# A change to a kernel

A Trainium2 kernel in Tile. Each change is traced through the code before it is run; then its result is given, and at the end why.

## The inputs

From the reference program:

~~~python
D_MODEL = 1024
BATCH = 1
SEQ = 1024
DEPTH = 2
HEAD_DIM = 64
DIFF_HEADS = D_MODEL // (4 * HEAD_DIM)
FOX_HEADS = D_MODEL // (2 * HEAD_DIM)
DIFF_QK = DIFF_HEADS * 2 * HEAD_DIM
DIFF_V = DIFF_HEADS * 2 * HEAD_DIM
FOX_QK = FOX_HEADS * HEAD_DIM
FOX_V = FOX_HEADS * HEAD_DIM
ATTN_IN_SPLIT = (DIFF_QK, DIFF_QK, DIFF_V, FOX_QK, FOX_QK, FOX_V, FOX_HEADS)
ATTN_IN_WIDTH = sum(ATTN_IN_SPLIT)
ATTN_OUT_WIDTH = DIFF_V + FOX_V
Q_BLOCK = 128
FORGET_BIAS_INIT = 3.0
RNN_BLOCK_W = 128
RNN_WIDTH = (4 * D_MODEL // 3) // RNN_BLOCK_W * RNN_BLOCK_W
RNN_BLOCKS = RNN_WIDTH // RNN_BLOCK_W
CONV_WIDTH = 4
RG_C = 8.0
D_FF = 4 * D_MODEL
PLE_DIM = 256
N_ATTN_LAYERS = (DEPTH + 1) // 2
N_REC_LAYERS = DEPTH // 2
NORM_EPS = 1e-6
SUBLN_EPS = 1e-5
kernel_name = "hybrid_diff_fox_rglru_block"
~~~

The reference program's inputs, by name, type and shape:

~~~text
x: float32 [1, 1024, 1024]
p: float32 [2, 1, 1024, 256]
ln_mix_pre: float32 [2, 1024]
ln_mix_post: float32 [2, 1024]
ln_mlp_pre: float32 [2, 1024]
ln_mlp_post: float32 [2, 1024]
mlp_w_up: float32 [2, 1024, 4096]
mlp_w_down: float32 [2, 4096, 1024]
ple_w_proj: float32 [2, 256, 1024]
ple_norm: float32 [2, 1024]
ple_w_gate: float32 [2, 1024, 1024]
attn_w_in: float32 [1, 1024, 3080]
attn_b_forget: float32 [1, 8]
attn_w_out: float32 [1, 1024, 1024]
diff_lambda_q1: float32 [1, 64]
diff_lambda_k1: float32 [1, 64]
diff_lambda_q2: float32 [1, 64]
diff_lambda_k2: float32 [1, 64]
diff_subln: float32 [1, 128]
rec_w_in: float32 [1, 1024, 2560]
rec_conv_w: float32 [1, 4, 1280]
rec_conv_b: float32 [1, 1280]
rec_wx: float32 [1, 10, 128, 128]
rec_bx: float32 [1, 1280]
rec_wa: float32 [1, 10, 128, 128]
rec_ba: float32 [1, 1280]
rec_a_param: float32 [1, 1280]
rec_w_out: float32 [1, 1280, 1024]
~~~

## The kernel

This version passes the check below. Parts that the changes do not touch are left out, as marked.

~~~python
import math
from contextlib import ExitStack
import concourse.bass as bass
import concourse.tile as tile
from concourse import bass_utils, mybir
from concourse.masks import make_identity
from concourse._compat import with_exitstack
F32 = mybir.dt.float32
F32R = mybir.dt.float32r
BF16 = mybir.dt.bfloat16
AF = mybir.ActivationFunctionType
ALU = mybir.AluOpType
PSUM = bass.MemoryType.PSUM
DRAM = bass.MemoryType.DRAM
P = 128
S = 1024
D = 1024
NT = S // P
KB = D // P
HD = 64
DH = 4
FH = 8
PD = 256
FF = 4096
RW = 1280
RB = RW // P
EPS = 1e-6
SUB_EPS = 1e-5
LAM_INIT = 0.8 - 0.6 * math.exp(-0.3 * 0)
NEG = -1.0e30
BIG = 3.0e38
WE = 1056
@with_exitstack
def tile_hybrid_trunk(
    ctx: ExitStack,
    tc: tile.TileContext,
    x, p, ln_mix_pre, ln_mix_post, ln_mlp_pre, ln_mlp_post, mlp_w_up, mlp_w_down,
    ple_w_proj, ple_norm, ple_w_gate, attn_w_in, attn_b_forget, attn_w_out,
    diff_lambda_q1, diff_lambda_k1, diff_lambda_q2, diff_lambda_k2, diff_subln,
    rec_w_in, rec_conv_w, rec_conv_b, rec_wx, rec_bx, rec_wa, rec_ba,
# ... lines 41 to 43 left out
):
    nc = tc.nc
    def f32(ap):
        return ap.bitcast(F32)
    const = ctx.enter_context(tc.tile_pool(name="const", bufs=1))
    dram = ctx.enter_context(tc.tile_pool(name="dram", bufs=1, space=DRAM))
    upool = ctx.enter_context(tc.tile_pool(name="upool", bufs=1))
    wpool = ctx.enter_context(tc.tile_pool(name="wpool", bufs=3))
    rpool = ctx.enter_context(tc.tile_pool(name="rpool", bufs=4))
    ps = ctx.enter_context(tc.tile_pool(name="ps", bufs=2, space=PSUM))
    ident = const.tile([P, P], F32, name="ident")
    make_identity(nc, ident)
    nhalf = const.tile([P, 1], F32, name="nhalf")
    nc.vector.memset(nhalf, -0.5)
    one1 = const.tile([P, 1], F32, name="one1")
    nc.vector.memset(one1, 1.0)
    def row_tile():
        return rpool.tile([P, D], F32, name="row")
    u_h = [upool.tile([P, KB, 512], F32R, name=f"uh{t}") for t in range(2)]
    u_l = [upool.tile([P, KB, 512], F32R, name=f"ul{t}") for t in range(2)]
    hD = [dram.tile([P, D], F32, name=f"hD{t}") for t in range(NT)]
    eD = [[dram.tile([P, D], F32, name=f"eD{l}_{t}") for t in range(NT)] for l in range(2)]
    def bank(tag):
        return ps.tile([P, 512], F32, name=tag, bufs=2 if tag == "tp" else 1)
    turn_ = [0]
    def any_bank():
        turn_[0] += 1
        return bank(("mm", "tp", "av", "tp")[turn_[0] % 4])
    def split(dst_h, dst_l, src):
        nc.scalar.copy(out=dst_h, in_=src)
        nc.vector.tensor_tensor(out=dst_l, in0=src, in1=f32(dst_h), op=ALU.subtract)
# ... lines 75 to 77 left out
    wcount = [0]
    def stage(src, a, n):
        raw = wpool.tile([P, WE], F32, name="wraw", bufs=2)
        pool, tag, nb = wslots[wcount[0] % len(wslots)]
        wcount[0] += 1
        wh = pool.tile([P, WE], F32R, name=tag + "h", bufs=nb)
        wl = pool.tile([P, WE], F32R, name=tag + "l", bufs=nb)
# ... lines 85 to 90 left out
        return w
    def stage_k(wap, k0, nk, c0, ncol):
        src = wap[k0 * P:(k0 + nk) * P, c0:c0 + ncol].rearrange("(k q) c -> q k c", q=P)
        return stage(src, nk, ncol)
    def stage_row(wap, r0):
        return stage_k(wap, r0, 1, 0, D)
    def mm3(dst, lh, ll, rh, rl, start, stop):
        nc.tensor.matmul(dst, lh, rh, start=start, stop=False)
        nc.tensor.matmul(dst, lh, rl, start=False, stop=False)
        nc.tensor.matmul(dst, ll, rh, start=False, stop=stop)
    def feat_group(dst, w, th):
        for kb in range(KB):
            mm3(dst, w.h[:, kb, :], w.l[:, kb, :], u_h[th][:, kb, :], u_l[th][:, kb, :],
                kb == 0, kb == KB - 1)
    def tok_group(dst, tb, pick, kbs=range(KB), lhs=None):
        th, j = divmod(tb, 4)
        sl = slice(j * P, (j + 1) * P)
        for kb in kbs:
            if lhs is None:
                lh, ll = u_h[th][:, kb, sl], u_l[th][:, kb, sl]
            else:
                lh, ll = lhs(kb, th, sl)
            rh, rl = pick(kb)
            mm3(dst, lh, ll, rh, rl, kb == kbs[0], kb == kbs[-1])
    def rms(small, junk, src, n=D, eps=EPS, scale=1.0):
        ss = small.tile([P, 1], F32, name="ss", bufs=4)
        nc.scalar.activation(out=junk, in_=src, func=AF.Square, scale=scale, accum_out=ss)
        ms = small.tile([P, 1], F32, name="ms", bufs=4)
        nc.gpsimd.tensor_scalar(out=ms, in0=ss, scalar1=1.0 / n, scalar2=eps,
                                op0=ALU.mult, op1=ALU.add)
        rs = small.tile([P, 1], F32, name="rs", bufs=4)
        nc.gpsimd.tensor_tensor(out=rs, in0=ms, in1=nhalf, op=ALU.pow)
        return rs
    def scale_gain(dst, src, rs, g):
        nc.vector.scalar_tensor_tensor(out=dst, in0=src, scalar=rs, in1=g,
                                       op0=ALU.mult, op1=ALU.mult)
    def to_u(tb, n):
        th, j = divmod(tb, 4)
        for hf in range(2):
            tp = any_bank()
            for q in range(4):
                kb = hf * 4 + q
                nc.tensor.transpose(tp[:, q * P:(q + 1) * P], n[:, kb * P:(kb + 1) * P], ident)
            dh = u_h[th][:, hf * 4:(hf + 1) * 4, j * P:(j + 1) * P]
            dl = u_l[th][:, hf * 4:(hf + 1) * 4, j * P:(j + 1) * P]
            split(dh, dl, tp.rearrange("p (k t) -> p k t", t=P))
    pend = []
    def to_u_later(tb, n):
        pend.append((tb, n))
    def need_u(tbs):
        todo = [q for q in pend if q[0] in tbs]
        pend[:] = [q for q in pend if q[0] not in tbs]
        for tb, n in todo:
            to_u(tb, n)
    def drain(keep):
        need_u([q[0] for q in pend[:max(0, len(pend) - keep)]])
    def bcast_row(dst, row):
        nc.sync.dma_start(out=dst, in_=row.broadcast_to(list(dst.shape)))
    def log_sigmoid(dst, z, work):
        shp = list(z.shape)
        def t(n):
            return work.tile(shp, F32, name=f"ls_{n}")
        az, e, d, t1, t2, acc = t("az"), t("e"), t("d"), t("t1"), t("t2"), t("acc")
# ... lines 154 to 166 left out
    cols = const.tile([P, 81], F32, name="cols")
    lsp = const.tile([P, RB], F32, name="lsp")
    nlsp = const.tile([P, RB], F32, name="nlsp")
    bfg = const.tile([P, FH], F32, name="bfg")
    neglam = const.tile([P, 1], F32, name="neglam")
    CW, CB, BX, BA, AP_, SUB = 0, 40, 50, 60, 70, 80
    rows = const.tile([81, P], F32, name="rows")
    def load_small():
        nc.sync.dma_start(out=rows[0:40, :], in_=rec_conv_w[0].rearrange("j (n q) -> (j n) q", q=P))
        for off, ap in ((CB, rec_conv_b), (BX, rec_bx), (BA, rec_ba), (AP_, rec_a_param)):
            nc.sync.dma_start(out=rows[off:off + RB, :], in_=ap[0].rearrange("(n q) -> n q", q=P))
        nc.sync.dma_start(out=rows[80:81, :], in_=diff_subln)
        bcast_row(bfg, attn_b_forget)
    def setup_small(work):
        tp = bank("tp")
        nc.tensor.transpose(tp[:, 0:81], rows, ident[0:81, 0:81])
        nc.scalar.copy(out=cols, in_=tp[:, 0:81])
        log_sigmoid(lsp, cols[:, AP_:AP_ + RB], work)
        nc.vector.tensor_scalar(out=lsp, in0=lsp, scalar1=8.0, scalar2=None, op0=ALU.mult)
        nc.vector.tensor_scalar(out=nlsp, in0=lsp, scalar1=-1.0, scalar2=None, op0=ALU.mult)
        nc.vector.tensor_scalar(out=cols[:, SUB:SUB + 1], in0=cols[:, SUB:SUB + 1],
                                scalar1=1.0 - LAM_INIT, scalar2=None, op0=ALU.mult)
        tmp = work.tile([P, 512], F32, name="st", bufs=2)
        lv = tmp[:, 0:4 * HD].rearrange("p (a d) -> p a d", d=HD)
        for i, ap in enumerate((diff_lambda_q1, diff_lambda_k1, diff_lambda_q2, diff_lambda_k2)):
            bcast_row(lv[:, i, :], ap)
        pr = tmp[:, 256:256 + HD]
        ls = tmp[:, 384:386]
        for i in range(2):
            nc.vector.tensor_tensor_reduce(out=pr, in0=lv[:, 2 * i, :], in1=lv[:, 2 * i + 1, :],
                                           scale=1.0, scalar=0.0, op0=ALU.mult, op1=ALU.add,
                                           accum_out=ls[:, i:i + 1])
        nc.scalar.activation(out=ls, in_=ls, func=AF.Exp)
        nc.vector.tensor_tensor(out=neglam, in0=ls[:, 1:2], in1=ls[:, 0:1], op=ALU.subtract)
        nc.vector.tensor_scalar(out=neglam, in0=neglam, scalar1=-LAM_INIT, scalar2=None, op0=ALU.add)
    def ple_setup(layer, work, pt_tag=("pt", 2), ph_tag="pth_", pl_tag="ptl_", hl_bufs=2):
        wt, g_ = [], []
        def one(tb):
            if not wt:
                raw = wpool.tile([P, WE], F32, name="wraw", bufs=2)
                g_.append(raw[:, 0:D])
                bcast_row(g_[0], ple_norm[layer:layer + 1, :])
                wt.extend(stage_row(ple_w_proj[layer], r) for r in range(2))
            pt = work.tile([P, PD], F32, name=pt_tag[0], bufs=pt_tag[1])
            nc.sync.dma_start(out=pt, in_=p[layer, 0, tb * P:(tb + 1) * P, :])
            tp = bank("tp")
            for q in range(2):
                nc.tensor.transpose(tp[:, q * P:(q + 1) * P], pt[:, q * P:(q + 1) * P], ident)
            ph = work.tile([P, PD], F32R, name=ph_tag, bufs=hl_bufs)
            pl = work.tile([P, PD], F32R, name=pl_tag, bufs=hl_bufs)
            split(ph, pl, tp[:, 0:PD])
            acc = ps.tile([P, D], F32, name="sc")
            for nh in range(2):
                cs = slice(nh * 512, (nh + 1) * 512)
                for k in range(2):
                    ks = slice(k * P, (k + 1) * P)
                    mm3(acc[:, cs], ph[:, ks], pl[:, ks], wt[k].h[:, 0, cs], wt[k].l[:, 0, cs],
                        k == 0, k == 1)
            e = row_tile()
            rs = rms(work, e, acc)
            scale_gain(e, acc, rs, g_[0])
            nc.sync.dma_start(out=eD[layer][tb], in_=e)
        return one
    def mixer_attention(woD):
        qD = [dram.tile([P, S], F32, name=f"qD{b}") for b in range(8)]
        kD = [dram.tile([P, S], F32, name=f"kD{b}") for b in range(8)]
        vD = [dram.tile([S, 256], F32, name=f"vD{b}") for b in range(4)]
        oD = [dram.tile([P, S], F32, name=f"oD{b}") for b in range(8)]
        offs = [P * (q * (q + 1)) // 2 for q in range(NT + 1)]
        frD = dram.tile([FH, offs[NT]], F32, name="frD")
        w_in = attn_w_in[0]
        with ExitStack() as cx:
            at = cx.enter_context(tc.tile_pool(name="at", bufs=1))
            zt = at.tile([P, NT, FH], F32, name="zt")
            upfront = [True]
            def feat_tile(c0, dst, scale):
                ws = []
                def group(th):
                    if not ws:
                        ws.append(stage_k(w_in, 0, KB, c0, P))
                    acc = any_bank() if upfront[0] else bank("mm")
                    need_u(range(th * 4, th * 4 + 4))
                    feat_group(acc, ws[0], th)
                    st = at.tile([P, 512], F32, name="st", bufs=2)
                    nc.scalar.mul(out=st, in_=acc, mul=scale)
                    nc.sync.dma_start(out=dst[:, th * 512:(th + 1) * 512], in_=st)
                return [lambda th=th: group(th) for th in range(2)]
            def tok_chunk(c0, dst, extra=0):
                n = 256 + extra
                ws = []
                def group(tb):
                    if not ws:
                        ws.extend(stage_k(w_in, 4 * i, 4, c0, n) for i in range(2))
                    acc = any_bank() if upfront[0] else bank("mm")
                    need_u([tb])
                    tok_group(acc[:, 0:n], tb,
                              lambda kb: (ws[kb // 4].h[:, kb % 4, :], ws[kb // 4].l[:, kb % 4, :]))
                    st = at.tile([P, 512], F32, name="st", bufs=2)
                    nc.scalar.copy(out=st[:, 0:256], in_=acc[:, 0:256])
                    nc.sync.dma_start(out=dst[tb * P:(tb + 1) * P, :], in_=st[:, 0:256])
                    if extra:
                        nc.vector.tensor_tensor(out=zt[:, tb, :], in0=acc[:, 256:n], in1=bfg, op=ALU.add)
                return [lambda tb=tb: group(tb) for tb in range(NT)]
            def load_dup(src, m):
                d = row_tile()
                for hf in range(2):
                    nc.sync.dma_start(out=d[hf * HD:(hf + 1) * HD, :], in_=src[m * HD:(m + 1) * HD, :])
                return d
            def load_map(blk, m):
                kd = load_dup(kD[blk], m)
                kh = at.tile([P, S], F32R, name="kh", bufs=3)
                kl = at.tile([P, S], F32R, name="kl", bufs=3)
                nc.scalar.copy(out=kh, in_=kd)
                nc.gpsimd.tensor_tensor(out=kl, in0=kd, in1=f32(kh), op=ALU.subtract)
                qd = load_dup(qD[blk], m)
                qs = at.tile([P, S], F32R, name="qs", bufs=3)
                nc.scalar.copy(out=qs, in_=qd)
                nc.gpsimd.tensor_tensor(out=qs[HD:P, :], in0=qd[HD:P, :], in1=f32(qs[HD:P, :]),
                                        op=ALU.subtract)
                return kh, kl, qs
            def load_v(c, c0):
                vr = row_tile().rearrange("q (k e) -> q k e", e=P)
                nc.sync.dma_start(out=vr, in_=vD[c].rearrange("(k q) e -> q k e", q=P)[:, :, c0:c0 + P])
                return vr
            def softmax(mp, qb, bias):
                kh, kl, qs = mp
                w = (qb + 1) * P
                sps = ps.tile([P, D], F32, name="sc")
# ... lines 295 to 299 left out
                sn = at.tile([P, S], F32, name="sn", bufs=5)
                nm = at.tile([P, 1], F32, name="nm", bufs=4)
                nc.vector.tensor_tensor_reduce(out=sn[:, :w], in0=sps[:, :w], in1=bias, scale=-1.0,
                                               scalar=BIG, op0=ALU.add, op1=ALU.min, accum_out=nm)
                z = at.tile([P, 1], F32, name="z", bufs=4)
                nc.scalar.activation(out=sn[:, :w], in_=sn[:, :w], func=AF.Exp, scale=-1.0,
                                     bias=nm, accum_out=z)
                r = at.tile([P, 1], F32, name="r", bufs=4)
                nc.vector.reciprocal(out=r, in_=z)
                return sn, r, z
            def attend(g, prob, av, terms):
                def turn(i):
# ... lines 312 to 319 left out
                    th = at.tile([P, 512], F32R, name="pth", bufs=2)
                    tl = at.tile([P, 512], F32R, name="ptl", bufs=2)
                    split(th[:, :n], tl[:, :n], tp[:, :n])
                    return th, tl
                def product(i, pt):
                    for kk in range(2):
                        kb = 2 * i + kk
                        full = not (i == g and kk == 1)
                        rc = slice(kk * 256, kk * 256 + (256 if full else P))
                        oc = slice(0, 256) if full else slice(P, 256)
                        for t, (lh, which) in enumerate(terms):
                            nc.tensor.matmul(av[:, oc], lh[:, kb, :], pt[which][:, rc],
                                             start=(kb == 0 and t == 0),
                                             stop=(kb == 2 * g + 1 and t == len(terms) - 1))
# ... lines 334 to 339 left out
            class Diff:
                def __init__(self, h, direct):
                    self.h, self.direct, self.inv = h, direct, {}
                def load(self):
                    h = self.h
                    self.bias = at.tile([P, S], F32, name="bias", bufs=2)
# ... lines 346 to 355 left out
                    self.vh = at.tile([P, NT, P], F32R, name="vh")
                    self.vl = at.tile([P, NT, P], F32R, name="vl")
                    split(self.vh, self.vl, vr)
                def scores(self, g):
                    prob = []
                    for j in range(2):
# ... lines 362 to 366 left out
                        c1 = at.tile([P, 1], F32, name="c1", bufs=4)
# ... lines 368 to 372 left out
                        r0s = at.tile([P, 1], F32, name="r0s", bufs=8)
# ... lines 374 to 376 left out
                def values(self, g, prob):
# ... lines 378 to 380 left out
                    o = at.tile([P, 256], F32, name="ot", bufs=2)
                    nc.scalar.copy(out=o, in_=av)
                    def norm():
# ... lines 384 to 386 left out
                        oq = at.tile([P, 256], F32, name="oq", bufs=2)
# ... lines 388 to 393 left out
                        def back():
# ... lines 395 to 405 left out
                            else:
                                of = at.tile([P, 256], F32, name="of", bufs=2)
# ... lines 408 to 411 left out
            class Fox:
                def __init__(self, h):
                    self.h = h
                def load(self):
                    pr, s = divmod(self.h, 2)
                    self.pr, self.s = pr, s
                    self.mn, self.lw = ((slice(0, HD), slice(HD, P)) if s == 0 else
                                        (slice(HD, P), slice(0, HD)))
                    self.mp = load_map(4 + pr, s)
                    vr = load_v(2 + pr // 2, (pr % 2) * P)
                    self.vs = at.tile([P, NT, P], F32R, name="vh" if s == 0 else "vl")
                    split(self.vs[:, :, self.mn], self.vs[:, :, self.lw], vr[:, :, s * HD:(s + 1) * HD])
                def scores(self, g):
                    prob = []
                    for j in range(2):
                        qb = 2 * g + j
                        w = (qb + 1) * P
                        b = at.tile([P, S], F32, name="bias", bufs=2)
# ... lines 430 to 439 left out
                def values(self, g, prob):
                    mn, lw = self.mn, self.lw
                    av = bank("av")[:, 0:256]
                    attend(g, prob, av, [(self.vs, 0), (self.vs, 1)])
                    tmp = at.tile([P, 256], F32, name="ot", bufs=2)
                    nc.scalar.copy(out=tmp[mn, :], in_=av[lw, :])
                    o = at.tile([P, 256], F32, name="of", bufs=2)
                    nc.vector.tensor_tensor(out=o[mn, :], in0=av[mn, :], in1=tmp[mn, :], op=ALU.add)
                    nc.sync.dma_start(out=oD[4 + self.pr][mn, g * 256:(g + 1) * 256], in_=o[mn, :])
            def forget_bias():
                lf = at.tile([P, NT, FH], F32, name="lf")
                log_sigmoid(lf, zt, at)
                fr = row_tile()
                tp = ps.tile([P, D], F32, name="sc")
# ... lines 454 to 459 left out
                for qb in range(NT):
                    w = (qb + 1) * P
                    rel = at.tile([P, S], F32, name="sn", bufs=5)
                    nc.vector.tensor_scalar(out=rel[0:FH, :w], in0=cum[0:FH, :w], scalar1=-1.0,
                                            scalar2=cum[0:FH, qb * P:qb * P + 1], op0=ALU.mult, op1=ALU.add)
                    nc.sync.dma_start(out=frD[:, offs[qb]:offs[qb] + w], in_=rel[0:FH, :w])
            def reload(blks):
                for b in blks:
                    t = row_tile()
                    nc.sync.dma_start(out=t, in_=oD[b])
                    for th in range(2):
                        cs = slice(th * 512, (th + 1) * 512)
                        split(u_h[th][:, b, :], u_l[th][:, b, :], t[:, cs])
            def feats(blk):
                c = blk * P if blk < 4 else 1536 + (blk - 4) * P
                return feat_tile(c, qD[blk], HD ** -0.5), feat_tile(c + 512, kD[blk], 1.0)
# ... lines 476 to 479 left out
            def block_work(blk):
                q, k = feats(blk)
                w = q + k
                if blk in vchunk:
                    c0, i, ex = vchunk[blk]
                    w = w + tok_chunk(c0, vD[i], extra=ex)
                return w
            q, k = feats(6)
            c0, i, ex = vchunk[6]
            v = tok_chunk(c0, vD[i], extra=ex)
            for f in v + [forget_bias] + q + k:
                f()
            upfront[0] = False
            ple = ple_setup(0, at, ("st", 2), "pth", "ptl", 2)
            def out_part():
                ws = {}
                def group(nh, tb):
                    if nh not in ws:
                        ws[nh] = [stage_k(attn_w_out[0], 4 + 2 * i, 2, nh * 512, 512) for i in range(2)]
                    acc = bank("mm")
                    tok_group(acc, tb, lambda kb: (ws[nh][(kb - 4) // 2].h[:, kb % 2, :],
                                                   ws[nh][(kb - 4) // 2].l[:, kb % 2, :]), range(4, KB))
                    st = at.tile([P, 512], F32, name="st", bufs=2)
                    nc.scalar.copy(out=st, in_=acc)
                    nc.sync.dma_start(out=woD[tb][:, nh * 512:(nh + 1) * 512], in_=st)
                return [lambda nh=nh, tb=tb: group(nh, tb) for nh in range(2) for tb in range(NT)]
# ... lines 506 to 513 left out
            def ensure(hd):
                if id(hd) not in loaded:
                    loaded.add(id(hd))
                    hd.load()
# ... lines 518 to 522 left out
                def fill(frac):
                    k = math.ceil(len(work) / max(1, left[blk] - 1) * frac)
                    for _ in range(min(k, len(work))):
                        work.pop(0)()
# ... lines 527 to 545 left out
    def mixer_recurrent(hyD):
        w_in = rec_w_in[0]
        HALO = 3
        with ExitStack() as cx:
            rp = cx.enter_context(tc.tile_pool(name="rp", bufs=1))
            g1 = ple_setup(1, rp)
            def col(off, n):
                return cols[:, off + n:off + n + 1]
            def special(**kw):
                ins = nc.scalar.activation(**kw)
                tc.stamp_issue_order_token(ins.ins, "rec_act")
            for c in range(RB // 2):
# ... lines 558 to 561 left out
                xrs = {n: rp.tile([P, HALO + S], F32, name="xr", bufs=2) for n in blks}
                order = [(n, th) for th in range(2) for n in blks] if c == 0 else \
                        [(n, th) for n in blks for th in range(2)]
                for n, th in order:
                    if th == 0:
                        nc.vector.memset(xrs[n][:, 0:HALO], 0.0)
                    need_u(range(th * 4, th * 4 + 4))
                    acc = any_bank()
                    feat_group(acc, wxr[n], th)
                    nc.scalar.copy(out=xrs[n][:, HALO + th * 512:HALO + (th + 1) * 512], in_=acc)
                for n in blks:
                    xr = xrs[n]
                    xc = rp.tile([P, S], F32, name="xc", bufs=2)
                    nc.scalar.activation(out=xc, in_=xr[:, HALO:HALO + S], func=AF.Identity,
                                         scale=col(CW + 3 * RB, n), bias=col(CB, n))
                    for j in range(3):
                        nc.vector.scalar_tensor_tensor(out=xc, in0=xr[:, j:j + S], scalar=col(CW + j * RB, n),
                                                       in1=xc, op0=ALU.mult, op1=ALU.add)
                    xcs[n] = xc
                    xh = rp.tile([P, S], F32R, name="xh", bufs=2)
                    xl = rp.tile([P, S], F32R, name="xl", bufs=2)
                    split(xh, xl, xc)
                    xhs[n] = (xh, xl)
                def gate(n):
                    w = stage_k(w_in, 0, KB, n * P, P)
                    y = rp.tile([P, S], F32, name="y", bufs=3)
                    for th in range(2):
                        acc = any_bank()
                        feat_group(acc, w, th)
                        special(out=y[:, th * 512:(th + 1) * 512], in_=acc, func=AF.Gelu_apprx_tanh)
                    ys[n] = y
                def block_gates(n):
                    wg = wpool.tile([P, WE], F32, name="wraw", bufs=2)
                    nc.sync.dma_start(out=wg[:, 0:P], in_=rec_wx[0, n])
                    nc.sync.dma_start(out=wg[:, P:2 * P], in_=rec_wa[0, n])
                    wgh = rp.tile([P, 2 * P], F32R, name="wgh", bufs=2)
                    wgl = rp.tile([P, 2 * P], F32R, name="wgl", bufs=2)
                    split(wgh, wgl, wg[:, 0:2 * P])
                    gx = rp.tile([P, S], F32, name="gx", bufs=3)
                    ga = rp.tile([P, S], F32, name="ga", bufs=2)
                    xh, xl = xhs[n]
                    for i, (dst, boff) in enumerate(((gx, BX), (ga, BA))):
                        acc = ps.tile([P, D], F32, name="sc")
                        ks = slice(i * P, (i + 1) * P)
                        for th in range(2):
                            cs = slice(th * 512, (th + 1) * 512)
                            mm3(acc[:, cs], wgh[:, ks], wgl[:, ks], xh[:, cs], xl[:, cs], True, True)
                        special(out=dst, in_=acc, func=AF.Sigmoid, bias=col(boff, n))
                    gxs[n], gas[n] = gx, ga
                if final:
                    gate(blks[0])
                    gate(blks[1])
                    block_gates(blks[0])
                    block_gates(blks[1])
                else:
                    later_gate = [blks[1]]
                    y0 = blks[0]
                    w0 = stage_k(w_in, 0, KB, y0 * P, P)
                    y = rp.tile([P, S], F32, name="y", bufs=3)
                    accs = []
# ... lines 622 to 632 left out
                for n in blks:
                    a = rp.tile([P, S], F32, name="a", bufs=2)
# ... lines 635 to 637 left out
                    m2 = rp.tile([P, S], F32, name="m2", bufs=1)
                    nc.scalar.activation(out=m2, in_=a, func=AF.Square)
                    nc.vector.scalar_tensor_tensor(out=gas[n], in0=m2, scalar=1.0, in1=gas[n],
                                                   op0=ALU.add, op1=ALU.mult)
                    nc.vector.tensor_tensor(out=gxs[n], in0=gxs[n], in1=xcs[n], op=ALU.mult)
                for n in blks:
                    special(out=gas[n], in_=gas[n], func=AF.Sqrt)
                    nc.vector.memset(gas[n][:, 0:1], 1.0)
                    nc.vector.tensor_tensor(out=gxs[n], in0=gxs[n], in1=gas[n], op=ALU.mult)
                    hs = row_tile()
                    nc.vector.tensor_tensor_scan(out=hs, data0=a_s[n], data1=gxs[n], initial=0.0,
                                                 op0=ALU.mult, op1=ALU.add)
                    nc.vector.tensor_tensor(out=hs, in0=hs, in1=ys[n], op=ALU.mult)
                    if final:
                        for th in range(2):
                            cs = slice(th * 512, (th + 1) * 512)
                            split(u_h[th][:, n - KB, :], u_l[th][:, n - KB, :], hs[:, cs])
                    else:
                        nc.sync.dma_start(out=hyD[n], in_=hs)
            for n in range(RB - KB, KB):
                t = rp.tile([P, HALO + S], F32, name="xr", bufs=2)[:, 0:S]
                nc.sync.dma_start(out=t, in_=hyD[n])
                for th in range(2):
                    cs = slice(th * 512, (th + 1) * 512)
                    split(u_h[th][:, n, :], u_l[th][:, n, :], t[:, cs])
            for tb in range(NT):
                g1(tb)
    class Main:
        def __init__(self, mp):
            self.mp = mp
            self.acc = [mp.tile([P, D], F32, name=f"acc{t}") for t in range(NT)]
            wslots.extend([(mp, "wB", 2)] * 2)
        def gain(self, row):
            g = self.mp.tile([P, D], F32, name="gain", bufs=2)
            bcast_row(g, row)
            return g
        def hrow(self, src=None):
            t = row_tile()
            if src is not None:
                nc.sync.dma_start(out=t, in_=src)
            return t
        def post(self, tb, g, src):
            h = self.hrow(src)
            junk = self.mp.tile([P, 512], F32, name="r", bufs=2).bitcast(BF16)
            a = self.acc[tb]
            rs = rms(self.mp, junk, a)
            scale_gain(a, a, rs, g)
            nc.gpsimd.tensor_tensor(out=h, in0=h, in1=a, op=ALU.add)
            return h
        def pre(self, tb, g, h):
            a = self.acc[tb]
            rs = rms(self.mp, a, h)
            scale_gain(a, h, rs, g)
            to_u_later(tb, a)
        def tok_product(self, wap, kbs, evac, lhs=None):
            for nh in range(2):
                w = {kb // 2: stage_k(wap, kb, 2, nh * 512, 512) for kb in kbs[::2]}
                for tb in range(NT):
                    acc = any_bank()
                    if nh == 0:
                        need_u([tb])
                    tok_group(acc, tb, lambda kb: (w[kb // 2].h[:, kb % 2, :], w[kb // 2].l[:, kb % 2, :]),
                              kbs, lhs)
                    if nh == 1:
                        drain(1)
                    evac(tb, nh, acc)
        def mlp(self, layer, done, ths=(0, 1)):
            NSC = FF // 512
            for c in range(NSC):
# ... lines 707 to 710 left out
                for fb, th in order:
# ... lines 712 to 717 left out
                    r = self.mp.tile([P, 512], F32, name="r", bufs=2)
                    hh = self.mp.tile([P, 512], F32R, name="hh", bufs=8)
                    hl = self.mp.tile([P, 512], F32R, name="hl", bufs=8)
# ... lines 721 to 726 left out
                for tb in range(NT):
                    th, j = divmod(tb, 4)
                    sl = slice(j * P, (j + 1) * P)
                    acc = ps.tile([P, D], F32, name="sc")
# ... lines 731 to 743 left out
        def mlp_and_ple(self, layer, last, ths=(0, 1)):
            g1 = self.gain(ln_mlp_post[layer:layer + 1, :])
            def after_mlp(tb):
                h = self.post(tb, g1, hD[tb])
                nc.sync.dma_start(out=hD[tb], in_=h)
                to_u_later(tb, h)
            self.mlp(layer, after_mlp, ths)
            g2 = None if last else self.gain(ln_mix_pre[layer + 1:layer + 2, :])
            def gate(tb, nh, acc):
                cs = slice(nh * 512, (nh + 1) * 512)
                a = self.acc[tb]
                e = self.mp.tile([P, 512], F32, name="hh", bufs=8)
                h = self.mp.tile([P, 512], F32, name="hl", bufs=8)
                nc.sync.dma_start(out=e, in_=eD[layer][tb][:, cs])
                nc.sync.dma_start(out=h, in_=hD[tb][:, cs])
                sg = self.mp.tile([P, 512], F32, name="r", bufs=2)
                nc.scalar.activation(out=sg, in_=acc, func=AF.Sigmoid)
                nc.vector.tensor_tensor(out=e, in0=e, in1=sg, op=ALU.mult)
                nc.vector.tensor_tensor(out=a[:, cs], in0=h, in1=e, op=ALU.add)
                if last:
                    nc.sync.dma_start(out=out[0, tb * P:(tb + 1) * P, cs], in_=a[:, cs])
                elif nh == 1:
                    nc.sync.dma_start(out=hD[tb], in_=a)
                    n = self.hrow()
                    rs = rms(self.mp, n, a)
                    scale_gain(n, a, rs, g2)
                    to_u_later(tb, n)
            self.tok_product(ple_w_gate[layer], range(KB), gate)
        def mix_out_split(self, layer, wap, src, part):
# ... lines 773 to 775 left out
            for tb in (4, 5, 6, 7, 0, 1, 2, 3):
                for nh in range(2):
                    cs = slice(nh * 512, (nh + 1) * 512)
                    pt = self.mp.tile([P, 512], F32, name="hh", bufs=8)
                    nc.sync.dma_start(out=pt, in_=part[tb][:, cs])
                    acc = any_bank()
                    tok_group(acc, tb, lambda kb: (w[nh][kb // 2].h[:, kb % 2, :], w[nh][kb // 2].l[:, kb % 2, :]),
                              range(4))
                    nc.vector.tensor_tensor(out=self.acc[tb][:, cs], in0=acc, in1=pt, op=ALU.add)
                drain(2)
                h = self.post(tb, g1, src(tb))
                nc.sync.dma_start(out=hD[tb], in_=h)
                self.pre(tb, g2, h)
        def mix_out(self, layer, wap, kbs, src, lhs=None):
            g1 = self.gain(ln_mix_post[layer:layer + 1, :])
            g2 = self.gain(ln_mlp_pre[layer:layer + 1, :])
            def after(tb, nh, acc):
                nc.scalar.copy(out=self.acc[tb][:, nh * 512:(nh + 1) * 512], in_=acc)
                if nh == 1:
                    h = self.post(tb, g1, src(tb))
                    nc.sync.dma_start(out=hD[tb], in_=h)
                    self.pre(tb, g2, h)
            self.tok_product(wap, kbs, after, lhs=lhs)
    with tc.tile_pool(name="start", bufs=1) as sp:
        g = sp.tile([P, D], F32, name="g0")
        xts = [sp.tile([P, D], F32, name=f"xt{t}") for t in range(NT)]
        for tb in range(NT):
            nc.sync.dma_start(out=xts[tb], in_=x[0, tb * P:(tb + 1) * P, :])
            if tb == 0:
                bcast_row(g, ln_mix_pre[0:1, :])
        load_small()
        for tb in range(NT):
            n = sp.tile([P, D], F32, name="xn", bufs=4)
            rs = rms(sp, n, xts[tb])
            scale_gain(n, xts[tb], rs, g)
            to_u(tb, n)
    woD = [dram.tile([P, D], F32, name=f"woD{t}") for t in range(NT)]
    mixer_attention(woD)
    with tc.tile_pool(name="main0", bufs=1) as mp:
        m = Main(mp)
        m.mix_out_split(0, attn_w_out[0], lambda tb: x[0, tb * P:(tb + 1) * P, :], woD)
        m.mlp_and_ple(0, False, (1, 0))
        del wslots[3:]
    hyD = [dram.tile([P, S], F32, name=f"hyD{n}") for n in range(RB)]
    mixer_recurrent(hyD)
    with tc.tile_pool(name="main1", bufs=1) as mp:
        m = Main(mp)
        extra = {}
        for n in range(RB - KB):
            t = m.hrow(hyD[n])
            for th in range(2):
                cs = slice(th * 512, (th + 1) * 512)
                hh = mp.tile([P, 512], F32R, name="hh", bufs=8)
                hl = mp.tile([P, 512], F32R, name="hl", bufs=8)
                split(hh, hl, t[:, cs])
                extra[n, th] = (hh, hl)
        m.mix_out(1, rec_w_out[0], list(range(2, RB)) + [0, 1], lambda tb: hD[tb],
                  lhs=lambda kb, th, sl: (extra[kb, th][0][:, sl], extra[kb, th][1][:, sl]) if kb < RB - KB
                  else (u_h[th][:, kb % KB, sl], u_l[th][:, kb % KB, sl]))
        m.mlp_and_ple(1, True)
_INS = ['x', 'p', 'ln_mix_pre', 'ln_mix_post', 'ln_mlp_pre', 'ln_mlp_post', 'mlp_w_up', 'mlp_w_down',
        'ple_w_proj', 'ple_norm', 'ple_w_gate', 'attn_w_in', 'attn_b_forget', 'attn_w_out',
        'diff_lambda_q1', 'diff_lambda_k1', 'diff_lambda_q2', 'diff_lambda_k2', 'diff_subln',
        'rec_w_in', 'rec_conv_w', 'rec_conv_b', 'rec_wx', 'rec_bx', 'rec_wa', 'rec_ba',
        'rec_a_param', 'rec_w_out']
_OUTS = [((1, 1024, 1024), 'float32')]
def kernel(**inputs):
# ... lines 843 to 849 left out
    for name in _INS:
        a = _np.ascontiguousarray(inputs[name])
        arrays[f"in_{name}_dram"] = a
        args.append(nc.dram_tensor(f"in_{name}_dram", a.shape, _mybir.dt.from_np(a.dtype), kind="ExternalInput").ap())
    for i, (shape, dtype) in enumerate(_OUTS):
        dt = _mybir.dt.from_np(_np.dtype(dtype))
        args.append(nc.dram_tensor(f"out_{i}_dram", shape, dt, kind="ExternalOutput").ap())
# ... lines 857 to 862 left out
~~~

## The check

Each version is built for the chip and then run in the instruction-level simulator with its race detector on. The run must end, and the outputs must be finite and agree with the reference within bounds. A version can fail by a data race, a semaphore race, a deadlock, NaN or inf, wrong values, a read of memory that it has not written, or a refusal by the build. The simulator fills memory that was never written with NaN and refuses most reads of bytes that still belong to an earlier tile. Tile gives a tile its slot at its first write; tiles of one tag take their slots in the order in which the code first writes them, while other ready work may be reordered; a deadlock over slots is found when the kernel is built.

## Change 1, to the kernel above

~~~diff
--- before.py
+++ after.py
@@ -30,6 +30,9 @@
 NEG = -1.0e30
 BIG = 3.0e38
 WE = 1056
+LEAD = 6
+NPRE = 4
+NLEAD = 8
 @with_exitstack
 def tile_hybrid_trunk(
     ctx: ExitStack,
@@ -102,7 +105,7 @@
         for kb in range(KB):
             mm3(dst, w.h[:, kb, :], w.l[:, kb, :], u_h[th][:, kb, :], u_l[th][:, kb, :],
                 kb == 0, kb == KB - 1)
-    def tok_group(dst, tb, pick, kbs=range(KB), lhs=None):
+    def tok_group(dst, tb, pick, kbs=range(KB), lhs=None, start=True, stop=True):
         th, j = divmod(tb, 4)
         sl = slice(j * P, (j + 1) * P)
         for kb in kbs:
@@ -111,7 +114,7 @@
             else:
                 lh, ll = lhs(kb, th, sl)
             rh, rl = pick(kb)
-            mm3(dst, lh, ll, rh, rl, kb == kbs[0], kb == kbs[-1])
+            mm3(dst, lh, ll, rh, rl, start and kb == kbs[0], stop and kb == kbs[-1])
     def rms(small, junk, src, n=D, eps=EPS, scale=1.0):
         ss = small.tile([P, 1], F32, name="ss", bufs=4)
         nc.scalar.activation(out=junk, in_=src, func=AF.Square, scale=scale, accum_out=ss)
@@ -176,7 +179,6 @@
         for off, ap in ((CB, rec_conv_b), (BX, rec_bx), (BA, rec_ba), (AP_, rec_a_param)):
             nc.sync.dma_start(out=rows[off:off + RB, :], in_=ap[0].rearrange("(n q) -> n q", q=P))
         nc.sync.dma_start(out=rows[80:81, :], in_=diff_subln)
-        bcast_row(bfg, attn_b_forget)
     def setup_small(work):
         tp = bank("tp")
         nc.tensor.transpose(tp[:, 0:81], rows, ident[0:81, 0:81])
@@ -199,14 +201,28 @@
         nc.scalar.activation(out=ls, in_=ls, func=AF.Exp)
         nc.vector.tensor_tensor(out=neglam, in0=ls[:, 1:2], in1=ls[:, 0:1], op=ALU.subtract)
         nc.vector.tensor_scalar(out=neglam, in0=neglam, scalar1=-LAM_INIT, scalar2=None, op0=ALU.add)
-    def ple_setup(layer, work, pt_tag=("pt", 2), ph_tag="pth_", pl_tag="ptl_", hl_bufs=2):
+    def ple_setup(layer, work, pt_tag=("pt", 2), ph_tag="pth_", pl_tag="ptl_", hl_bufs=2, own=None):
         wt, g_ = [], []
-        def one(tb):
+        def weights():
+            if own is None:
+                g_.append(wpool.tile([P, WE], F32, name="wraw", bufs=2)[:, 0:D])
+            else:
+                g_.append(work.tile([P, D], F32, name="gx", bufs=3))
+            bcast_row(g_[0], ple_norm[layer:layer + 1, :])
+            for r in range(2):
+                if own is None:
+                    w = stage_row(ple_w_proj[layer], r)
+                    wt.append((w.h[:, 0, :], w.l[:, 0, :]))
+                else:
+                    wh, wl = own()
+                    rw = wpool.tile([P, WE], F32, name="wraw", bufs=2)
+                    nc.sync.dma_start(out=rw[:, 0:D], in_=ple_w_proj[layer, r * P:(r + 1) * P, :])
+                    split(wh, wl, rw[:, 0:D])
+                    wt.append((wh, wl))
+        ready = {}
+        def prep(tb):
             if not wt:
-                raw = wpool.tile([P, WE], F32, name="wraw", bufs=2)
-                g_.append(raw[:, 0:D])
-                bcast_row(g_[0], ple_norm[layer:layer + 1, :])
-                wt.extend(stage_row(ple_w_proj[layer], r) for r in range(2))
+                weights()
             pt = work.tile([P, PD], F32, name=pt_tag[0], bufs=pt_tag[1])
             nc.sync.dma_start(out=pt, in_=p[layer, 0, tb * P:(tb + 1) * P, :])
             tp = bank("tp")
@@ -215,18 +231,23 @@
             ph = work.tile([P, PD], F32R, name=ph_tag, bufs=hl_bufs)
             pl = work.tile([P, PD], F32R, name=pl_tag, bufs=hl_bufs)
             split(ph, pl, tp[:, 0:PD])
+            ready[tb] = (ph, pl)
+        def one(tb):
+            if tb not in ready:
+                prep(tb)
+            ph, pl = ready.pop(tb)
             acc = ps.tile([P, D], F32, name="sc")
             for nh in range(2):
                 cs = slice(nh * 512, (nh + 1) * 512)
                 for k in range(2):
                     ks = slice(k * P, (k + 1) * P)
-                    mm3(acc[:, cs], ph[:, ks], pl[:, ks], wt[k].h[:, 0, cs], wt[k].l[:, 0, cs],
+                    mm3(acc[:, cs], ph[:, ks], pl[:, ks], wt[k][0][:, cs], wt[k][1][:, cs],
                         k == 0, k == 1)
             e = row_tile()
             rs = rms(work, e, acc)
             scale_gain(e, acc, rs, g_[0])
             nc.sync.dma_start(out=eD[layer][tb], in_=e)
-        return one
+        return prep, one
     def mixer_attention(woD):
         qD = [dram.tile([P, S], F32, name=f"qD{b}") for b in range(8)]
         kD = [dram.tile([P, S], F32, name=f"kD{b}") for b in range(8)]
@@ -251,9 +272,9 @@
                     nc.scalar.mul(out=st, in_=acc, mul=scale)
                     nc.sync.dma_start(out=dst[:, th * 512:(th + 1) * 512], in_=st)
                 return [lambda th=th: group(th) for th in range(2)]
-            def tok_chunk(c0, dst, extra=0):
+            def tok_chunk(c0, dst, extra=0, ws=None):
                 n = 256 + extra
-                ws = []
+                ws = [] if ws is None else ws
                 def group(tb):
                     if not ws:
                         ws.extend(stage_k(w_in, 4 * i, 4, c0, n) for i in range(2))
@@ -486,11 +507,39 @@
                 return w
             q, k = feats(6)
             c0, i, ex = vchunk[6]
-            v = tok_chunk(c0, vD[i], extra=ex)
-            for f in v + [forget_bias] + q + k:
+            gain = at.tile([P, S], F32, name="bias", bufs=2)
+            xts = {}
+            def load_x(tb):
+                xts[tb] = row_tile()
+                nc.sync.dma_start(out=xts[tb], in_=x[0, tb * P:(tb + 1) * P, :])
+            def norm_x(tb):
+                n = at.tile([P, S], F32, name="sn", bufs=5)
+                rs = rms(at, n, xts[tb])
+                scale_gain(n, xts[tb], rs, gain)
+                to_u_later(tb, n)
+                if tb + 4 < NT:
+                    load_x(tb + 4)
+            load_x(0)
+            bcast_row(gain, ln_mix_pre[0:1, :])
+            load_x(1)
+            wv = [stage_k(w_in, 4 * j, 4, c0, 256 + ex) for j in range(2)]
+            load_x(2)
+            bcast_row(bfg, attn_b_forget)
+            load_x(3)
+            v = tok_chunk(c0, vD[i], extra=ex, ws=wv)
+            norm_x(0)
+            norm_x(1)
+            need_u([0])
+            for tb in range(NT):
+                if tb + 2 < NT:
+                    norm_x(tb + 2)
+                need_u([tb + 1])
+                v[tb]()
+            load_small()
+            for f in [forget_bias] + q + k:
                 f()
             upfront[0] = False
-            ple = ple_setup(0, at, ("st", 2), "pth", "ptl", 2)
+            _, ple = ple_setup(0, at, ("st", 2), "pth", "ptl", 2)
             def out_part():
                 ws = {}
                 def group(nh, tb):
@@ -548,7 +597,7 @@
         HALO = 3
         with ExitStack() as cx:
             rp = cx.enter_context(tc.tile_pool(name="rp", bufs=1))
-            g1 = ple_setup(1, rp)
+            p1, g1 = ple_setup(1, rp, own=lambda: [rp.tile([P, S], F32R, name=t, bufs=2) for t in ("xh", "xl")])
             def col(off, n):
                 return cols[:, off + n:off + n + 1]
             def special(**kw):
@@ -565,10 +614,16 @@
                 for n, th in order:
                     if th == 0:
                         nc.vector.memset(xrs[n][:, 0:HALO], 0.0)
+                    if c == 0 and th == 1 and n == blks[0]:
+                        for tb in range(NPRE):
+                            g1(tb)
                     need_u(range(th * 4, th * 4 + 4))
                     acc = any_bank()
                     feat_group(acc, wxr[n], th)
                     nc.scalar.copy(out=xrs[n][:, HALO + th * 512:HALO + (th + 1) * 512], in_=acc)
+                if c == 0:
+                    for tb in range(NPRE, NT):
+                        g1(tb)
                 for n in blks:
                     xr = xrs[n]
                     xc = rp.tile([P, S], F32, name="xc", bufs=2)
@@ -591,7 +646,7 @@
                         special(out=y[:, th * 512:(th + 1) * 512], in_=acc, func=AF.Gelu_apprx_tanh)
                     ys[n] = y
                 def block_gates(n):
-                    wg = wpool.tile([P, WE], F32, name="wraw", bufs=2)
+                    wg = rp.tile([P, 2 * P], F32, name="wg", bufs=2)
                     nc.sync.dma_start(out=wg[:, 0:P], in_=rec_wx[0, n])
                     nc.sync.dma_start(out=wg[:, P:2 * P], in_=rec_wa[0, n])
                     wgh = rp.tile([P, 2 * P], F32R, name="wgh", bufs=2)
@@ -609,9 +664,9 @@
                         special(out=dst, in_=acc, func=AF.Sigmoid, bias=col(boff, n))
                     gxs[n], gas[n] = gx, ga
                 if final:
+                    block_gates(blks[0])
                     gate(blks[0])
                     gate(blks[1])
-                    block_gates(blks[0])
                     block_gates(blks[1])
                 else:
                     later_gate = [blks[1]]
@@ -640,6 +695,7 @@
                     nc.vector.scalar_tensor_tensor(out=gas[n], in0=m2, scalar=1.0, in1=gas[n],
                                                    op0=ALU.add, op1=ALU.mult)
                     nc.vector.tensor_tensor(out=gxs[n], in0=gxs[n], in1=xcs[n], op=ALU.mult)
+                hss = {}
                 for n in blks:
                     special(out=gas[n], in_=gas[n], func=AF.Sqrt)
                     nc.vector.memset(gas[n][:, 0:1], 1.0)
@@ -647,26 +703,28 @@
                     hs = row_tile()
                     nc.vector.tensor_tensor_scan(out=hs, data0=a_s[n], data1=gxs[n], initial=0.0,
                                                  op0=ALU.mult, op1=ALU.add)
-                    nc.vector.tensor_tensor(out=hs, in0=hs, in1=ys[n], op=ALU.mult)
-                    if final:
+                    hss[n] = hs
+                    if not final:
+                        nc.vector.tensor_tensor(out=hs, in0=hs, in1=ys[n], op=ALU.mult)
+                        nc.sync.dma_start(out=hyD[n], in_=hs)
+                if final:
+                    for n in blks:
+                        nc.vector.tensor_tensor(out=hss[n], in0=hss[n], in1=ys[n], op=ALU.mult)
                         for th in range(2):
                             cs = slice(th * 512, (th + 1) * 512)
-                            split(u_h[th][:, n - KB, :], u_l[th][:, n - KB, :], hs[:, cs])
-                    else:
-                        nc.sync.dma_start(out=hyD[n], in_=hs)
+                            split(u_h[th][:, n - KB, :], u_l[th][:, n - KB, :], hss[n][:, cs])
             for n in range(RB - KB, KB):
                 t = rp.tile([P, HALO + S], F32, name="xr", bufs=2)[:, 0:S]
                 nc.sync.dma_start(out=t, in_=hyD[n])
                 for th in range(2):
                     cs = slice(th * 512, (th + 1) * 512)
                     split(u_h[th][:, n, :], u_l[th][:, n, :], t[:, cs])
-            for tb in range(NT):
-                g1(tb)
     class Main:
         def __init__(self, mp):
             self.mp = mp
             self.acc = [mp.tile([P, D], F32, name=f"acc{t}") for t in range(NT)]
             wslots.extend([(mp, "wB", 2)] * 2)
+            wcount[0] = 0
         def gain(self, row):
             g = self.mp.tile([P, D], F32, name="gain", bufs=2)
             bcast_row(g, row)
@@ -689,15 +747,30 @@
             rs = rms(self.mp, a, h)
             scale_gain(a, h, rs, g)
             to_u_later(tb, a)
-        def tok_product(self, wap, kbs, evac, lhs=None):
+        def tok_product(self, wap, kbs, evac, lhs=None, lead=0):
             for nh in range(2):
                 w = {kb // 2: stage_k(wap, kb, 2, nh * 512, 512) for kb in kbs[::2]}
+                def pick(kb):
+                    return w[kb // 2].h[:, kb % 2, :], w[kb // 2].l[:, kb % 2, :]
+                begun = {}
+                if lead and nh == 0:
+                    for tb in range(NLEAD):
+                        if tb < 4:
+                            begun[tb] = any_bank()
+                        else:
+                            if tb % 2 == 0:
+                                pair = ps.tile([P, D], F32, name="sc")
+                            begun[tb] = pair[:, (tb % 2) * 512:(tb % 2 + 1) * 512]
+                        tok_group(begun[tb], tb, pick, kbs[:lead], lhs, stop=False)
                 for tb in range(NT):
-                    acc = any_bank()
-                    if nh == 0:
-                        need_u([tb])
-                    tok_group(acc, tb, lambda kb: (w[kb // 2].h[:, kb % 2, :], w[kb // 2].l[:, kb % 2, :]),
-                              kbs, lhs)
+                    if tb in begun:
+                        acc = begun[tb]
+                        tok_group(acc, tb, pick, kbs[lead:], lhs, start=False)
+                    else:
+                        acc = any_bank()
+                        if nh == 0:
+                            need_u([tb])
+                        tok_group(acc, tb, pick, kbs, lhs)
                     if nh == 1:
                         drain(1)
                     evac(tb, nh, acc)
@@ -787,28 +860,16 @@
                 nc.sync.dma_start(out=hD[tb], in_=h)
                 self.pre(tb, g2, h)
         def mix_out(self, layer, wap, kbs, src, lhs=None):
-            g1 = self.gain(ln_mix_post[layer:layer + 1, :])
-            g2 = self.gain(ln_mlp_pre[layer:layer + 1, :])
+            g = []
             def after(tb, nh, acc):
                 nc.scalar.copy(out=self.acc[tb][:, nh * 512:(nh + 1) * 512], in_=acc)
+                if not g:
+                    g.extend(self.gain(ln[layer:layer + 1, :]) for ln in (ln_mix_post, ln_mlp_pre))
                 if nh == 1:
-                    h = self.post(tb, g1, src(tb))
+                    h = self.post(tb, g[0], src(tb))
                     nc.sync.dma_start(out=hD[tb], in_=h)
-                    self.pre(tb, g2, h)
-            self.tok_product(wap, kbs, after, lhs=lhs)
-    with tc.tile_pool(name="start", bufs=1) as sp:
-        g = sp.tile([P, D], F32, name="g0")
-        xts = [sp.tile([P, D], F32, name=f"xt{t}") for t in range(NT)]
-        for tb in range(NT):
-            nc.sync.dma_start(out=xts[tb], in_=x[0, tb * P:(tb + 1) * P, :])
-            if tb == 0:
-                bcast_row(g, ln_mix_pre[0:1, :])
-        load_small()
-        for tb in range(NT):
-            n = sp.tile([P, D], F32, name="xn", bufs=4)
-            rs = rms(sp, n, xts[tb])
-            scale_gain(n, xts[tb], rs, g)
-            to_u(tb, n)
+                    self.pre(tb, g[1], h)
+            self.tok_product(wap, kbs, after, lhs=lhs, lead=LEAD)
     woD = [dram.tile([P, D], F32, name=f"woD{t}") for t in range(NT)]
     mixer_attention(woD)
     with tc.tile_pool(name="main0", bufs=1) as mp:
@@ -821,17 +882,20 @@
     with tc.tile_pool(name="main1", bufs=1) as mp:
         m = Main(mp)
         extra = {}
-        for n in range(RB - KB):
-            t = m.hrow(hyD[n])
-            for th in range(2):
-                cs = slice(th * 512, (th + 1) * 512)
-                hh = mp.tile([P, 512], F32R, name="hh", bufs=8)
-                hl = mp.tile([P, 512], F32R, name="hl", bufs=8)
-                split(hh, hl, t[:, cs])
-                extra[n, th] = (hh, hl)
-        m.mix_out(1, rec_w_out[0], list(range(2, RB)) + [0, 1], lambda tb: hD[tb],
-                  lhs=lambda kb, th, sl: (extra[kb, th][0][:, sl], extra[kb, th][1][:, sl]) if kb < RB - KB
-                  else (u_h[th][:, kb % KB, sl], u_l[th][:, kb % KB, sl]))
+        def spilled(n, th):
+            if (n, th) not in extra:
+                t = m.hrow(hyD[n])
+                for i in range(2):
+                    hh = mp.tile([P, 512], F32R, name="hh", bufs=8)
+                    hl = mp.tile([P, 512], F32R, name="hl", bufs=8)
+                    split(hh, hl, t[:, i * 512:(i + 1) * 512])
+                    extra[n, i] = (hh, hl)
+            return extra[n, th]
+        def lhs(kb, th, sl):
+            if kb < RB - KB:
+                return [t[:, sl] for t in spilled(kb, th)]
+            return u_h[th][:, kb % KB, sl], u_l[th][:, kb % KB, sl]
+        m.mix_out(1, rec_w_out[0], list(range(2, RB)) + [0, 1], lambda tb: hD[tb], lhs=lhs)
         m.mlp_and_ple(1, True)
 _INS = ['x', 'p', 'ln_mix_pre', 'ln_mix_post', 'ln_mlp_pre', 'ln_mlp_post', 'mlp_w_up', 'mlp_w_down',
         'ple_w_proj', 'ple_norm', 'ple_w_gate', 'attn_w_in', 'attn_b_forget', 'attn_w_out',
~~~

### Trace

1. Hunks in order.
   - Constants LEAD=6, NPRE=4, NLEAD=8.
   - `tok_group` gains `start`/`stop`, which are matmul accumulate flags.
   - `load_small` loses the `bfg` load.
   - `ple_setup` splits into `weights`, `prep` and `one`, and an optional `own` supplies weight tiles. Tags: `gx`, `xh`, `xl`, `wraw`.
   - `tok_chunk` accepts pre-staged `ws`.
   - The attention prologue now loads and normalises x, using tags `row`, `bias`, `sn`. `load_small` moves after the value chunk.
   - Recurrent: `g1` moves into c == 0, `wg` moves from `wraw` to pool `rp`, the final gates are reordered, and the final multiply with `ys` is delayed.
   - `Main` resets `wcount`. `tok_product` opens eight accumulation groups early. `mix_out` loads gains lazily. The start pool goes. `spilled` loads hyD lazily.

2. `bfg`: who writes it before `in1=bfg`? `bcast_row(bfg, attn_b_forget)` stands between `load_x(2)` and `load_x(3)`, ahead of every `v[tb]()`. It is a whole-tile write and Tile orders the read behind it.

3. `rows`: `setup_small` transposes it, and its call sits in left-out lines. The new `load_small()` precedes `forget_bias`, `q` and `k`. A call among the unseen lines before it would read unwritten bytes, but nothing printed shows one there. The row ranges 0:40, 40:50, 50:60, 60:70, 70:80 and 80:81 still cover all 81 rows.

4. Prologue slots. `row` has 4 buffers, and `load_x(0..3)` takes all four. `norm_x(0)` reads `xts[0]` in `rms` and `scale_gain`, then `load_x(4)` takes the slot that this last read frees. Nothing earlier in code waits on that load. `norm_x(3)` loads x block 7; `norm_x(4..7)` load nothing.
   - `sn` has 5 buffers. Before the loop n0 and n1 exist, and `need_u([0])` consumes n0. Trip tb=0 makes n2, transposes n1 and runs v[0]. Trip 5 makes n7 and transposes n6. Trip 6 transposes n7. Trip 7 calls `need_u([8])`, which matches nothing. At most about three tiles are alive.
   - `gain` holds one of the two `bias` slots until `norm_x(7)`, and no other printed `bias` tile is needed before that.

5. Is u written before it is read? v[tb] reads only columns of block tb, transposed one trip earlier; v[7] uses block 7 transposed in trip 6. `q` and `k` come after all eight blocks. `wv` is two staged tiles of 4*(256+ex). With ex = 8 that is 1056 = WE; the `vchunk` lines are left out, and `ex` is the same value as before.

6. PLE for layer 0: `wt` now holds `(w.h[:, 0, :], w.l[:, 0, :])` and `mm3` takes `wt[k][0][:, cs]`, the same bytes as `wt[k].h[:, 0, cs]`. `one` calls `prep` when the block is not in `ready`, so the instruction order is unchanged. The return is unpacked as `_, ple` and `p1, g1`.

7. PLE for layer 1: do the borrowed `xh`/`xl` slots jam? `weights` runs in g1(0), taking `gx` slot one of three, then two `xh` and two `xl`, which is every slot. The order at c == 0 is (b0,0), (b1,0), then g1(0..3), (b0,1), (b1,1), then g1(4..7). The first real `xh = rp.tile(...)` comes after g1(7) in code, and g1(7)'s matmuls need nothing from it. The `gx` gain is likewise last read in g1(7), before `block_gates`. The pieces are [P,1024] F32R written by `split` from `rw`, so the matmul operands keep their dtype.

8. Rows during g1. `pend` after main0: each nh=1 trip drains to one and the evacuation adds one, so blocks 6 and 7 stay pending with two `row` slots held. Their transposes come in `need_u(range(4, 8))`, after g1(0..3). Can g1's `e` then starve? Two slots are free. e0 and e1 take them, and e2 waits for e0's store, which depends on nothing pending. So the four rows are enough. g1 holds no `any_bank` across the call: `acc = any_bank()` comes after g1 and after `need_u`. `sc` has two slots, each freed by `scale_gain`.

9. Space in `rp`: growth is `wg`, 2 × 1024 = 2048 bytes per partition.
   - Printed `rp` tags: xr 8216, xc 8192, xh 8192, xl 8192, y 12288, wgh and wgl 4096, gx 12288, ga 8192, a 8192, m2 4096, pt/pth_/ptl_ 6144, wg 2048. Together 90136.
   - Others: upool 65536, row 16384, wraw 8448. The `wslots` line is left out; three pairs would be 25344. Printed constants are about 1500.
   - The sum is near 207400 against about 208 KiB (224 KiB less 16 KiB of descriptor scratch in the Trainium skill's SBUF page). It fits on printed terms with about 5.5 KB over. The total cannot be formed exactly, since left-out lines may add constants or `rp` tiles.

10. Final gates: `block_gates(blks[0])`, then two gates, then `block_gates(blks[1])`. `gx` and `y` have three slots each; two may still belong to c=3, whose last readers are earlier in code. The `special` issue order follows code order, so no activation is stamped ahead of one that it needs.
    - The delayed multiply keeps two `hs` rows alive out of four. `hss[n]` is written by the scan before it is read, for both n. Then u indices n-KB = 0 and 1 are overwritten after every `feat_group` in code.

11. Lead phase, nh = 0. `kbs` = 2..9,0,1, and `kbs[:6]` = 2..7. Blocks 0–3 take four consecutive `any_bank` tags, which are always one mm, one av and two tp. Blocks 4–7 take two `sc` tiles of two banks, one half each. Eight banks, eight groups, one group per bank. Does a `start` destroy another group's partial sum? Per the Trainium skill's PSUM page, the first matmul's flag clears bits over one 2 KiB bank × the quadrants written, so each stays in its own bank.
    - Flags: phase one has start at kb=2 and stop=False; phase two has start=False at kb=8 and stop at kb=1. Every group gets one start.

12. With all eight banks held, does phase two need another? It runs `tok_group` with kbs 8, 9, 0, 1. `spilled` does a row load and `split` from SBUF, no bank. The evacuation is a `scalar.copy` into `acc[tb]` plus two DMA gains at nh = 0; `post`/`pre` run at nh == 1 only. So banks free one by one, and nh = 1 starts with `any_bank` afterwards. `need_u` is skipped for begun blocks, yet `pend` was emptied in the recurrent mixer, whose c == 0 groups call it for both halves. u indices 2..7 come from hyD and 0,1 from the final blocks.

13. Weights: `kbs[::2]` = 2,4,6,8,0 gives five tiles on five slots (three plus two `wB`). The `wcount` reset only fixes the rotation's phase; five consecutive stages still touch each slot once. nh = 1 staging waits for nh = 0 reads, which come earlier. `mlp` staging is left out.

14. `spilled(0,0)` fills `extra[0,0]` and `extra[0,1]`, and n=1 likewise: four of eight `hh`/`hl` slots, first written before use and read last in nh = 1. Block 4 finds its th=1 half already there. hyD[0..1] were stored in earlier iterations. `g.extend` fills both gains before `g[0]` is read.

15. Weighing: no fault was followed to the end. The riskiest new access is the eight-bank lead, closed by the phase-two loop taking `acc = begun[tb]` with no `any_bank`. Leftover doubts are the unseen `setup_small` call and the space total. The forecast is a pass.

Verdict before the run: it passes the check (chance of passing: 82 in 100).

### Result

The version passed the check.

## Why change 1 passed

A near version read memory that it had not written, or went out of bounds:

~~~text
RuntimeError: Attempt to read data for sbuf tensor bfg_112 (id: 16) accessed memory that's uninitialized
~~~

From that version to this one:

~~~diff
--- before.py
+++ after.py
@@ -180,5 +180,4 @@
             nc.sync.dma_start(out=rows[off:off + RB, :], in_=ap[0].rearrange("(n q) -> n q", q=P))
         nc.sync.dma_start(out=rows[80:81, :], in_=diff_subln)
-        bcast_row(bfg, attn_b_forget)
     def setup_small(work):
         tp = bank("tp")
@@ -526,10 +525,14 @@
             wv = [stage_k(w_in, 4 * j, 4, c0, 256 + ex) for j in range(2)]
             load_x(2)
+            bcast_row(bfg, attn_b_forget)
             load_x(3)
             v = tok_chunk(c0, vD[i], extra=ex, ws=wv)
             norm_x(0)
+            norm_x(1)
+            need_u([0])
             for tb in range(NT):
-                if tb + 1 < NT:
-                    norm_x(tb + 1)
+                if tb + 2 < NT:
+                    norm_x(tb + 2)
+                need_u([tb + 1])
                 v[tb]()
             load_small()
~~~

The easiest place to break was `bfg`. The value chunk reads it in `in0=acc[:, 256:n], in1=bfg` whenever `extra` is nonzero, and the change moves `load_small()` behind the loop that calls `v[tb]()`.

In the kernel before the change `load_small()` ran in the `start` pool block, before `mixer_attention`, so its `bcast_row(bfg, attn_b_forget)` came first. Here that line is taken out of `load_small` and placed between `load_x(2)` and `load_x(3)`, ahead of every `v[tb]()`. The write covers the whole tile, and Tile orders the later reads behind it.

The near version kept the load inside `load_small`, with the call already after the loop. The first value group therefore added a `bfg` that nothing had written. The message names it: `sbuf tensor bfg_112 ... accessed memory that's uninitialized`. The `need_u` and `norm_x` lines that also differ write nothing into `bfg`.

The deciding rule comes from the code and the message: Tile tracks the accesses as traced, so a load traced after its reader cannot feed it.

The other large risk, eight open accumulation groups, holds because each has its own bank and starts once; phase two reuses `begun[tb]`. The skill's PSUM page confines a start to one bank and the quadrants written. Chip behaviour: not run.

The trace in hindsight. The forecast was right. Step 2 decided it: it asked who writes `bfg` and closed on the line that the near version lacked. Steps 11 and 12 closed the bank risk. Recounted, step 9's list of printed `rp` tags leaves out `ss`, `ms` and `rs`, four [P, 1] tiles each, which `rms(work, e, acc)` makes in that pool; they are too small to change its outcome. Step 3 rested on the left-out call of `setup_small`, and step 9 on the left-out `wslots` line; steps 5, 10 and 13 also touched unseen lines. The pass settles both open doubts of step 15: `rows` is loaded before its transpose, and the space suffices.

To carry over. When a change moves a helper that loads several small constants to a later point, list every tile that it writes and find each one's first reader in code order; any tile read before the new place needs its own earlier load.
